# A change to a kernel

A Trainium2 kernel in raw Bass. Each change is traced through the code before it is run; then its result is given, and at the end why.

## The inputs

From the reference program:

~~~python
D_MODEL = 1024
BATCH = 1
SEQ = 1024
DEPTH = 1
N_MIXERS = 2
N_ATTN_LAYERS = (DEPTH + N_MIXERS - 1) // N_MIXERS
N_SSM_LAYERS = DEPTH // N_MIXERS
ATTN_HEAD_DIM = 64
ATTN_HEADS = D_MODEL // ATTN_HEAD_DIM
Q_BLOCK = 128
SSM_EXPAND = 2
SSM_D_INNER = SSM_EXPAND * D_MODEL
SSM_HEAD_DIM = 64
SSM_HEADS = SSM_D_INNER // SSM_HEAD_DIM
SSM_GROUPS = 8
SSM_STATE = 128
SSM_CONV = 4
SSM_CHUNK = 128
SSM_XBC = SSM_D_INNER + 2 * SSM_GROUPS * SSM_STATE
FFN_DIM = 2816
FFN_CONV = 3
PLE_DIM = 256
LN_EPS = 1e-5
RMS_EPS = 1e-5
DEEPNORM_ALPHA = (2 * DEPTH) ** 0.25
DEEPNORM_BETA = (8 * DEPTH) ** -0.25
RET_HEADS = 4
RET_HEAD_DIM = D_MODEL // 2 // RET_HEADS
RET_WIDTH = RET_HEADS * RET_HEAD_DIM
RET_CHUNK = 128
DN_HEADS = 4
DN_HEAD_DIM = D_MODEL // 2 // DN_HEADS
DN_WIDTH = DN_HEADS * DN_HEAD_DIM
DN_CHUNK = 64
CONV_WIDTH = 4
ROPE_THETA = 10000.0
N_GROUPS = 4
EXPERTS_PER_GROUP = 8
N_EXPERTS = N_GROUPS * EXPERTS_PER_GROUP
TOP_K = 2
D_EXPERT = D_MODEL // 2
N_MOD = 6
def setup_inputs(seed=0):
    out = dict(first_inputs(seed))
    for name, value in second_inputs(seed + 1).items():
        if name != "x":
            out[name + "_2"] = value
    return out
def setup_inputs(seed=0):
    import zlib
    import numpy as np
    out = dict(_drawn_inputs(seed))
    spreads = {}
    factors = {'ffn_conv_b': 3.982,
     'ple_b_gate': 8.0,
     'norm1_w_2': 3.395,
     'dn_norm_w_2': 6.807,
     'norm2_w_2': 2.821,
     'b_group_2': 8.701,
     'b_expert_2': 8.0,
     'final_norm_w_2': 26.423}
    for name, (base, spread) in spreads.items():
        noise = np.random.default_rng([zlib.crc32(name.encode()), seed]).standard_normal(out[name].shape)
        drawn = base * np.exp(spread * noise) if base else spread * noise
        out[name] = __import__('jax').numpy.asarray(drawn.astype(out[name].dtype))
    for name, factor in factors.items():
        out[name] = (out[name] * factor).astype(out[name].dtype)
    return out
~~~

## The kernel

This version passes the check below. Parts that the changes do not touch are left out, as marked.

~~~python
import itertools
from contextlib import ExitStack
import numpy as np
import concourse.bass as bass
from concourse import mybir
F32 = mybir.dt.float32
F32R = mybir.dt.float32r
BF16 = mybir.dt.bfloat16
I32 = mybir.dt.int32
U32 = mybir.dt.uint32
ALU = mybir.AluOpType
ACT = mybir.ActivationFunctionType
AX_X = mybir.AxisListType.X
ds = bass.ds
P = 128
T = 1024
D = 1024
TT = T // P
DT = D // P
HALF = 512
NH = D // HALF
# ... lines 22 to 31 left out
MHD = 128
MW = MH * MHD
QKV = 3 * MW // P
N_MOD = 6
GROUPS = 4
PER_GROUP = 8
EXPERTS = GROUPS * PER_GROUP
# ... lines 39 to 50 stand in the diff
FIXED = 3
OTHERS = EXPERTS - FIXED
STRIDE = 18
HT = DE // P
UPS = DT
# ... lines 56 to 62 left out
def group(pe, out, operands):
    last = len(operands) - 1
    for n, (stationary, moving) in enumerate(operands):
        ins = pe.matmul(out, stationary, moving, start=(n == 0), stop=(n == last))
    return ins
def split_group(pe, out, operands, start=True, stop=True):
    last = 3 * len(operands) - 1
# ... lines 70 to 79 left out
def thin_group(pe, out, w, xT, tiles):
    cols, chunk = P // tiles, T // tiles
# ... lines 82 to 90 left out
V_LOW, VT_LOW, Q_HIGH, K_HIGH, V_HIGH, VT_HIGH, Q_LOW, K_LOW = range(8)
GROUP_SIZE = (4, 1, 4, 4, 4, 1, 4, 4)
GROUP_AT = (0,) + tuple(itertools.accumulate(GROUP_SIZE))
# ... lines 94 to 96 left out
def stage_attention(nc, d, m):
    with ExitStack() as ctx:
        def sb(name, shape, dt=F32):
            return ctx.enter_context(nc.sbuf_tensor(name, shape, dt))
# ... lines 101 to 140 left out
        ps = m.ps
# ... lines 142 to 223 left out
        def _(pe):
            def product(s, h, k, bank):
                cols = slice(h * HALF, (h + 1) * HALF)
# ... lines 227 to 230 left out
            def piece(u, n):
                p, g = u // TT, PIECE_GROUP[n]
                part = n - GROUP_AT[g]
# ... lines 234 to 238 left out
                else:
                    of, j, h = (p, -1, int(g == V_HIGH)) if g in (V_LOW, V_HIGH) else qk_of(p, g)
# ... lines 241 to 245 left out
            def scores(u):
# ... lines 247 to 255 left out
                for b in range((width + HALF - 1) // HALF):
                    cols = slice(b * HALF, min(width, (b + 1) * HALF))
# ... lines 258 to 431 left out
        def _(act):
# ... lines 433 to 435 left out
            def fill_copy(u, n):
# ... lines 437 to 446 left out
                else:
                    of, j, h = qk_of(p, g)
# ... lines 449 to 495 left out
            for u in range(UNITS):
                p, t = u // TT, u % TT
                ends = [n for n in pieces(u) if n + 1 in GROUP_AT]
                late = u % TT in (0, 4)
# ... lines 500 to 514 left out
        ins = pe.transpose(ps[:, bank + k // 4, (k % 4) * P:(k % 4 + 1) * P], rows[:, k * P:(k + 1) * P],
                           ident)
# ... lines 517 to 570 left out
def stage_attention_out(nc, d, m):
    with ExitStack() as ctx:
        def sb(name, shape, dt=F32):
            return ctx.enter_context(nc.sbuf_tensor(name, shape, dt))
# ... lines 575 to 581 left out
        x_turned, high_done, low_done = sem("ao_x_turned"), sem("x1_high_done"), sem("x1_low_done")
        spilled = sem("ao_x1_spilled")
        ps = m.ps
# ... lines 585 to 614 left out
        def _(dve):
            def low(t):
# ... lines 617 to 660 left out
def stage_ffn_up(nc, d, m):
    with ExitStack() as ctx:
        def sb(name, shape, dt=F32):
            return ctx.enter_context(nc.sbuf_tensor(name, shape, dt))
# ... lines 665 to 671 left out
        gate = sb("ffn_gate", [P, 2, T])
# ... lines 673 to 676 left out
        ps = m.ps
# ... lines 678 to 715 left out
        def _(act):
            act.wait_ge(taps_loaded, 32)
            with act.Fori(0, FT // 2) as i:
                for s in range(2):
# ... lines 720 to 722 left out
                    act.activation(conv[:, s, :], g_of(s), ACT.Identity, bias=bias[:, ds(c, 1)],
                                   scale=taps[:, ds(c, 1), TAPS - 1]).then_inc(tap2, 1)
                    act.wait_ge(tap0, c + 1)
                    act.wait_ge(gated[s], i)
                    act.activation(gate[:, s, :], conv[:, s, :], ACT.Gelu).then_inc(gelued, 1)
        @block.vector
        def _(dve):
            dve.wait_ge(taps_loaded, 32)
            with dve.Fori(0, FT // 2) as i:
                for s in range(2):
                    c = 2 * i + s
                    dve.wait_ge(tap2, c + 1)
                    dve.scalar_tensor_tensor(conv[:, s, 1:T], g_of(s)[:, 0:T - 1], taps[:, ds(c, 1), 1],
                                             conv[:, s, 1:T], ALU.mult, ALU.add).then_inc(tap1, 1)
                    dve.wait_ge(tap1, c + 1)
                    dve.scalar_tensor_tensor(conv[:, s, 2:T], g_of(s)[:, 0:T - 2], taps[:, ds(c, 1), 0],
# ... lines 739 to 741 left out
                    dve.tensor_tensor(m.hT[:, ds(c, 1), :].rearrange("p c t -> p (c t)"), gate[:, s, :], u_of(s),
                                      ALU.mult).then_inc(gated[s], 1)
# ... lines 744 to 752 stand in the diff
        self.w, self.wp, self.pT, self.bg, self.z, self.c, self.wa, self.nw, self.square = m.ple_tiles
        self.loaded = [sem(f"ple_loaded{n}") for n in range(NH)]
# ... lines 755 to 766 left out
    def load_rows(self, sp):
        sp.dma_start(self.c[:], self.d["c"]).then_inc(self.c_loaded, 16)
        sp.dma_start(self.bg[:], self.d["ple_b_gate"].partition_broadcast(P)).then_inc(self.rows_loaded, 16)
    def load_gate(self, sp, n):
        sp.dma_start(self.w[:, n], self.d["ple_w_gate"][n]).then_inc(self.loaded[n], 16)
    def load_modulation(self, sp):
# ... lines 773 to 775 left out
        sp.dma_start(self.m.mod[0:1, :], self.d["b_ada"].partition_broadcast(1)).then_inc(self.b_loaded, 16)
        for n in range(N_MOD):
            load(0, n)
        sp.dma_start(self.nw[:, 0, :], self.d["norm1_w"].partition_broadcast(P)).then_inc(self.norm_w_loaded, 16)
        sp.dma_start(self.nw[:, 1, :], self.d["norm2_w"].partition_broadcast(P)).then_inc(self.norm_w_loaded, 16)
# ... lines 781 to 786 left out
    def on_tensor(self, pe, turn, turned_out):
        def spread_mod(j):
# ... lines 789 to 791 left out
            pe.matmul(self.ps[:, 6 + j % 2, :], self.m.ones[:], self.m.mod[:, j * HALF:(j + 1) * HALF],
                      start=True, stop=True).then_inc(self.mod_summed, 1)
        for t in range(TT):
            rows = slice(t * P, (t + 1) * P)
            for n in range(NH):
# ... lines 797 to 803 stand in the diff
                elif TT // 2 <= i < TT:
                    turn(i)
                if late == 0:
# ... lines 807 to 811 left out
                elif n == 0:
# ... lines 813 to 815 left out
                group(pe, self.ps[:, b, :], [(self.m.xT[:, k, rows], self.w[:, n, k, :]) for k in range(DT)])
# ... lines 817 to 825 left out
    def on_scalar(self, act, turn_out):
        act.wait_ge(self.c_loaded, 16)
        act.activation(self.c[:], self.c[:], ACT.Silu).then_inc(self.c_silu, 1)
# ... lines 829 to 836 left out
            act.activation(self.square[:], self.m.res[:, t, :], ACT.Square, accum_out=self.m.norm1_ss[:, t:t + 1]
                           ).then_inc(self.squared, 1)
# ... lines 839 to 845 stand in the diff
            act.wait_ge(self.biased, i + 1)
            act.activation(self.z[:, i % 2], self.z[:, i % 2], ACT.Sigmoid).then_inc(self.gated, 1)
            if late >= 0:
                mod_copy(late + 2)
# ... lines 850 to 852 left out
    def on_vector(self, dve):
# ... lines 854 to 870 left out
        for i in range(NH * TT):
            t, n = i // NH, i % NH
            b = 2 * (i % self.SLOTS_PLE)
            cols = slice(n * HALF, (n + 1) * HALF)
# ... lines 875 to 877 left out
                norm_scale(1)
            dve.wait_ge(self.summed, i + 1)
# ... lines 880 to 886 stand in the diff
            dve.tensor_tensor(self.z[:, i % 2], self.z[:, i % 2], self.ps[:, b + 1, :], ALU.mult).then_inc(self.scaled, 1)
            dve.wait_ge(self.scaled, i + 1)
            dve.tensor_tensor(self.m.res[:, t, cols], self.m.res[:, t, cols], self.z[:, i % 2], ALU.add
                              ).then_inc(self.added, 1)
def stage_ffn_down_and_input(nc, d, m):
    with ExitStack() as ctx:
        def sb(name, shape, dt=F32):
            return ctx.enter_context(nc.sbuf_tensor(name, shape, dt))
# ... lines 895 to 906 left out
        x_turned, x_turned_out = sem("x2_turned"), sem("x2_turned_out")
        x1_loaded = sem("down_x1_loaded")
        ps = m.ps
# ... lines 910 to 913 left out
        def feature_read(eng, k):
            eng.wait_ge(h_split[k % 2], PAIRS + k // 2 + 1)
        def over_features(eng, body, between=None):
            pairs = FT // 2
            for half in range(2):
                before = half * pairs
# ... lines 920 to 937 left out
        def _(sp):
            def load(half, s, k, before, first, last):
                if isinstance(before, int) and before == 0:
                    return
                sp.wait_ge(w_split[s], before)
                sp.dma_start(w[:, s], d["ffn_w_down"][at(k)].rearrange("a p n -> p (a n)")
                             ).then_inc(loaded[s], 16)
            sp.dma_start(norm.g[:], d["ln_ffn_g"].partition_broadcast(P)).then_inc(g_loaded, 16)
            sp.dma_start(norm.b[:], d["ln_ffn_b"].partition_broadcast(P)).then_inc(g_loaded, 16)
# ... lines 947 to 964 left out
        def _(act):
            def high(half, s, k, before, first, last):
# ... lines 967 to 992 left out
        def _(pool):
            def low(half, s, k, before, first, last):
# ... lines 995 to 1003 left out
        def _(pe):
            def multiply(half, s, k, before, first, last):
                pe.wait_ge(h_split[s], before + 1)
                pe.wait_ge(w_split[s], before + 1)
                for t in range(BACK):
                    for n in range(NH):
                        if first and half:
                            pe.wait_ge(added, NH * t + n + 1)
                        c, cols = slice(t * P, (t + 1) * P), slice(n * HALF, (n + 1) * HALF)
# ... lines 1013 to 1029 left out
        def _(dve):
            def low(half, s, k, before, first, last):
# ... lines 1032 to 1069 left out
        def sb(name, shape, dt=F32):
            return ctx.enter_context(nc.sbuf_tensor(name, shape, dt))
# ... lines 1072 to 1121 left out
ROW_CHUNKS = 3
def stage_project_rows(nc, d, m):
    with ExitStack() as ctx:
        def sb(name, shape, dt=F32):
            return ctx.enter_context(nc.sbuf_tensor(name, shape, dt))
# ... lines 1127 to 1136 left out
        rows = sb("dn_rows", [P, 2, MH])
# ... lines 1138 to 1151 left out
        ps = m.ps
        shape = [P, TT, MH]
        N = TT * MH
        STEPS = ROW_CHUNKS * DT
# ... lines 1156 to 1186 left out
        def _(pe):
            def tile(s, t):
# ... lines 1189 to 1191 left out
                part = slice(t * P, (t + 1) * P)
# ... lines 1193 to 1356 left out
        def sb(name, shape, dt=F32):
            return ctx.enter_context(nc.sbuf_tensor(name, shape, dt))
# ... lines 1359 to 1362 left out
        tables, kdecay = m.ret_tables, m.ret_kdecay
# ... lines 1364 to 1384 left out
        cols_summed, tap3, tapped, silued = (sem("rc_" + n) for n in (
            "cols_summed", "tap3", "tapped", "silued"))
        squared, picked, rooting, rooted, inverted, stored = (sem("l2_" + n) for n in (
            "squared", "picked", "rooting", "rooted", "inverted", "stored"))
        spread_loaded = [sem("l2_spread_loaded0"), sem("l2_spread_loaded1")]
        normed = sem("l2_normed")
        ps = m.ps
# ... lines 1392 to 1599 left out
def stage_delta(nc, d, m):
    with ExitStack() as ctx:
        def sb(name, shape, dt=F32):
            return ctx.enter_context(nc.sbuf_tensor(name, shape, dt))
# ... lines 1604 to 1627 left out
        masked, y_sum, y_out, w_sum, x_sum, w_done, x_done = (two("dn_" + n) for n in (
            "masked", "y_sum", "y_out", "w_sum", "x_sum", "w_done", "x_done"))
# ... lines 1630 to 1638 left out
        ps = m.ps
# ... lines 1640 to 1642 left out
        PIECES_PER_PAIR = 2 * GATE_CHUNKS * TT // CHUNK_PAIRS
# ... lines 1644 to 1885 left out
        def _(pe):
            def gate_piece(i, n):
                g, part = n // 2 + PIECES_PER_PAIR // 2 * i, n % 2
# ... lines 1889 to 2003 left out
def stage_mix_out_and_norm(nc, d, m):
    with ExitStack() as ctx:
        def sb(name, shape, dt=F32):
            return ctx.enter_context(nc.sbuf_tensor(name, shape, dt))
        def sem(name):
            return nc.alloc_semaphore(name)
        LATE = (TT - 2, TT - 1)
# ... lines 2011 to 2014 left out
        part = sb("mix_part", [P, 2, HALF])
# ... lines 2016 to 2029 left out
        ps = m.ps
# ... lines 2031 to 2114 left out
        def _(dve):
# ... lines 2116 to 2132 left out
            late = m.d_inv[:, LATE[0]:, :]
            dve.wait_ge(squared, 2)
            dve.tensor_scalar(late, late, 1.0 / MHD, EPS, ALU.mult, ALU.add).then_inc(meaned, 1)
            dve.wait_ge(rooted, 1)
            dve.reciprocal(late, late).then_inc(inverted, 1)
# ... lines 2138 to 2144 left out
            for j, t in enumerate(LATE):
                gate = m.mixed[:, t, MW:2 * MW]
# ... lines 2147 to 2149 left out
            for i in range(NH * TT):
                t, n = i // NH, i % NH
                cols = slice(n * HALF, (n + 1) * HALF)
# ... lines 2153 to 2170 left out
def stage_route(nc, d, m):
    with ExitStack() as ctx:
        def sb(name, shape, dt=F32):
            return ctx.enter_context(nc.sbuf_tensor(name, shape, dt))
# ... lines 2175 to 2191 left out
        hot = sb("hot", [P, TOP, TT, EXPERTS])
# ... lines 2193 to 2198 left out
        number, moved, first, own_key, own_blocks, rank, turn, seat = (
            sb("expert_" + n, [EXPERTS, 1]) for n in (
                "number", "moved", "first", "own_key", "own_blocks", "rank", "turn", "seat"))
        seats = sb("expert_seats", [EXPERTS, EXPERTS])
        before = sb("blocks_before", [EXPERTS, EXPERTS])
# ... lines 2204 to 2210 stand in the diff
        token = sb("slot_token_f", [P, STEPS])
        slot_block = sb("slot_block", [P, TOP, TT])
        slot_row = sb("slot_row", [P, TOP, TT])
        at_row = sb("at_row", [P, TOP, TT, P], F32R)
        at_block = sb("at_block", [P, TOP, TT, STEPS], F32R)
# ... lines 2216 to 2221 left out
        seats_ready, seats_summed, before_ready, before_summed, ended_summed, half_ready, half_summed = (
            sem("route_" + n) for n in ("seats_ready", "seats_summed", "before_ready", "before_summed",
                                        "ended_summed", "half_ready", "half_summed"))
        ps = m.ps
        block = ctx.enter_context(nc.Block())
        @block.sync
        def _(sp):
            def load_up(e):
                for n in range(UPS):
# ... lines 2231 to 2233 left out
            def load_down(e):
                for k in range(HT):
                    if e:
                        sp.wait_ge(m.down_loaded[k], 16 * e)
# ... lines 2238 to 2246 stand in the diff
                load_up(e)
                if e == 1:
                    load_down(1)
        @block.tensor
        def _(pe):
            pe.wait_ge(loaded, 80)
            thin_group(pe, ps[:, 0, :], w, m.xT, NH).then_inc(cols_summed, 1)
            pe.wait_ge(cols_out, 1)
            for q in range(HALF // P):
                ins = pe.transpose(ps[:, 4, q * P:(q + 1) * P], log_cols[:, q * P:(q + 1) * P], m.ident[:])
# ... lines 2257 to 2260 left out
            pe.matmul(ps[:, 2, 0:TT * EXPERTS], m.ones[:], flat, start=True, stop=True).then_inc(ranked, 1)
            few = slice(0, EXPERTS)
            pe.wait_ge(seats_ready, 1)
            pe.matmul(ps[:, 5, few], m.ones[few, :], seats[:], start=True, stop=True).then_inc(seats_summed, 1)
            pe.wait_ge(before_ready, 1)
            pe.matmul(ps[:, 6, few], m.ones[few, :], before[:], start=True, stop=True).then_inc(before_summed, 1)
            pe.matmul(ps[:, 7, 0:2 * EXPERTS], m.ones[few, :], by_seat[:].rearrange("p c e -> p (c e)"),
                      start=True, stop=True).then_inc(ended_summed, 1)
            for j in range(TOP):
                pe.wait_ge(blocks_marked, j + 1)
                pe.wait_ge(rows_marked, j + 1)
                for t in range(TT):
                    ins = pe.matmul(ps[:, 3, 0:STEPS], at_row[:, j, t, :], at_block[:, j, t, :],
# ... lines 2274 to 2280 stand in the diff
        @block.scalar
        def _(act):
# ... lines 2283 to 2289 left out
        def _(dve):
            done = 0
            def then(ins):
                nonlocal done
                done += 1
                ins.then_inc(step, 1)
                dve.wait_ge(step, done)
# ... lines 2297 to 2367 left out
            dve.tensor_scalar(seats[:], diagonal, seat[:], None, ALU.mult).then_inc(seats_ready, 1)
# ... lines 2369 to 2386 left out
            for j in range(TOP):
                then(dve.tensor_tensor(at_block[:, j], row(iota[:, 0:STEPS], STEPS), along(slot_block[:, j, :], STEPS),
                                       ALU.is_equal))
                dve.tensor_tensor(at_block[:, j], at_block[:, j], along(ids[:], STEPS), ALU.mult
# ... lines 2391 to 2394 left out
            dve.wait_ge(ended_summed, 1)
            end = ps[:, 7, EXPERTS:2 * EXPERTS]
# ... lines 2397 to 2415 stand in the diff
            return ctx.enter_context(nc.sbuf_tensor(name, shape, dt))
        def sem(name):
            return nc.alloc_semaphore(name)
        ring = sb("moe_ring", [P, COPIES, D])
# ... lines 2420 to 2427 stand in the diff
        raw_up, raw_down, gate2 = m.raw_up, m.raw_down, m.gate2
        up_loaded, down_loaded = m.up_loaded, m.down_loaded
        indexed, up_used, down_used = (sem("moe_" + n) for n in ("indexed", "up_used", "down_used"))
        gathered = m.gathered
# ... lines 2432 to 2443 stand in the diff
            last = eng.value_load(m.last_pair[0:1, 0:1], min_val=STEPS_MIN - 1, max_val=STEPS - 1)
            body(0)
            with eng.Fori(1, last + 1) as i:
                body(i)
            return last
        def earlier(eng, sem, value):
# ... lines 2450 to 2467 stand in the diff
                if n in UP_BY[by]:
                    eng.wait_ge(up_loaded[n], 16 * expert + 16)
                    wait_up_slot(eng, h, s, n)
                    copy(ring[:, up_slot(s, n)], raw_up[:, ds(expert % UP_RING, 1), n].rearrange("p a n -> p (a n)")
                         ).then_inc(up_copied[by], 1)
        def copy_down(eng, copy, by, h, s, expert, end=False):
            for k in DOWN_BY[by]:
                eng.wait_ge(down_loaded[k], 16 * expert + 16)
                if end:
                    eng.wait_ge(up_used, 8 * h + k + 5)
                else:
                    eng.wait_ge(up_used, 8 * h + k + 9)
                copy(ring[:, down_slot(s, k)], raw_down[:, ds(expert % DOWN_RING, 1), k].rearrange("p a n -> p (a n)")
                     ).then_inc(down_copied[by], 1)
# ... lines 2482 to 2488 stand in the diff
                    done, value = copied(UP_BY, up_copied, n, last)
                    sp.wait_ge(done, value)
                    sp.wait_ge(up_loaded[n], 16 * seat)
                    sp.dma_start(raw_up[:, seat % UP_RING, n],
                                 d["w13"][ds(expert, 1), :, n].rearrange("a p n -> p (a n)")).then_inc(up_loaded[n], 16)
            def load_down(seat, expert):
                if seat >= DOWN_RING:
                    last = last_of(seat - DOWN_RING)
                for k in range(HT):
                    if seat >= DOWN_RING:
                        done, value = copied(DOWN_BY, down_copied, k, last)
                        sp.wait_ge(done, value)
                    sp.wait_ge(down_loaded[k], 16 * seat)
                    sp.dma_start(raw_down[:, seat % DOWN_RING, k],
                                 d["w2"][ds(expert, 1), :, k].rearrange("a p n -> p (a n)")).then_inc(down_loaded[k], 16)
# ... lines 2504 to 2509 left out
            last = last_of(free)
# ... lines 2511 to 2515 left out
        def _(pool):
            def gather(i, nth):
                pool.tensor_copy(index[:], m.slot_token[:, ds(i, 1)]).then_inc(indexed, 1)
                pool.wait_ge(indexed, nth)
                pool.tensor_tensor(spare[:], m.ident[:, 0:1], m.ident[:, 1:2], ALU.add)
                pool.indirect_dma_start(x[:], None, d["h2_rows"],
                                        bass.IndirectOffsetOnAxis(ap=index[:], axis=0),
                                        bounds_check=T - 1, oob_is_err=False).then_inc(gathered, 16)
            pool.indirect_dma_start(x[:], None, d["h2_rows"],
# ... lines 2525 to 2537 stand in the diff
                pe.wait_ge(gathered, 16 * i + 16)
# ... lines 2539 to 2551 stand in the diff
                pe.wait_ge(hid_out, h + 1)
                pe.wait_ge(y_out, h + 1)
                for k in range(HT):
                    done, value = copied(DOWN_BY, down_copied, k, h)
# ... lines 2556 to 2600 stand in the diff
                act.activation(hidT[:].rearrange("p k n -> p (k n)"), ps[:, 6, 0:HT * ROWS], ACT.Copy
# ... lines 2602 to 2675 stand in the diff
            return ctx.enter_context(nc.sbuf_tensor(name, shape, dt))
        def sem(name):
            return nc.alloc_semaphore(name)
        DEEP = 4
        y = [[sb(f"y{j}{s}", [P, D]) for s in range(DEEP)] for j in range(TOP)]
# ... lines 2681 to 2685 left out
        gathered = [sem(f"fin_gathered{s}") for s in range(DEEP)]
        loaded, first, gated, added, squared, meaned, rooted, inverted, normed, stored = (
# ... lines 2688 to 2691 left out
        def _(pool):
            for t in range(TT):
# ... lines 2694 to 2696 left out
                for j in range(TOP):
                    pool.indirect_dma_start(y[j][s][:], None, d["y_rows"],
                                            bass.IndirectOffsetOnAxis(ap=m.slot[:, j, t:t + 1], axis=0)
                                            ).then_inc(gathered[s], 16)
# ... lines 2701 to 2724 left out
        def _(act):
            def weigh(t):
                act.wait_ge(gathered[t % DEEP], 16 * TOP * (t // DEEP + 1))
# ... lines 2728 to 2741 left out
        def _(sp):
            sp.dma_start(w[:], d["final_norm_w"].partition_broadcast(P)).then_inc(loaded, 16)
            for t in range(TT):
                sp.wait_ge(normed, t + 1)
                sp.dma_start(out[:, t, :], m.res[:, t, :]).then_inc(stored, 16)
            sp.wait_ge(stored, 16 * TT)
# ... lines 2748 to 2750 left out
def retention_tables():
# ... lines 2752 to 2758 left out
    tables = np.stack([decay, qdecay, sdecay]).transpose(2, 0, 1, 3).reshape(P, 3, MW)
# ... lines 2760 to 2771 left out
def build_program(nc, d, out):
    with ExitStack() as ctx:
        m = Memory()
        m.ps = ctx.enter_context(nc.psum_tensor("ps", [P, 8, HALF], F32))
        m.consts = ctx.enter_context(nc.sbuf_tensor("consts", [P, P * len(CONSTS)], F32))
        m.consts_loaded = ctx.enter_context(nc.semaphore("consts_loaded"))
        m.ident, m.ones, m.upto, m.before, m.ahead = (
            m.consts[:, n * P:(n + 1) * P] for n in range(len(CONSTS)))
        def sb(stack, name, shape, dt=F32, side=None):
            return stack.enter_context(nc.sbuf_tensor(name, shape, dt, side=side))
# ... lines 2782 to 2787 left out
def first_block(nc, d, m, sb, ctx):
# ... lines 2789 to 2811 left out
    with ExitStack() as s1:
# ... lines 2813 to 2815 left out
        m.down_loaded = [s1.enter_context(nc.semaphore(f"down_loaded{s}")) for s in range(2)]
# ... lines 2817 to 2821 left out
        m.xT = sb(ctx, "xT", [P, DT, T], F32, "right")
# ... lines 2823 to 2829 left out
def route_tables(m, sb, stack, of=""):
# ... lines 2831 to 2852 left out
def second_block(nc, d, m, sb, out, ctx):
    ahead = ExitStack()
    with ExitStack() as s1:
# ... lines 2856 to 2882 left out
        m.d_inv = sb(s1, "d_inv", [P, TT, MH])
        m.dn_norm_w = sb(s1, "dn_norm_w", [P, MHD])
# ... lines 2885 to 2887 left out
        m.mix_loaded = [s1.enter_context(nc.semaphore(f"mix_loaded{n}")) for n in range(NH)]
        with nc.cleanup_on_exit():
            stage_delta(nc, d, m)
        m.mod = sb(s1, "mod", [P, 3 * D], F32, "right")
        m.route_loaded = ctx.enter_context(nc.semaphore("route_loaded"))
        with nc.cleanup_on_exit():
            stage_mix_out_and_norm(nc, d, m)
# ... lines 2895 to 2909 stand in the diff
        m.up_loaded = [nc.alloc_semaphore(f"moe_up_loaded{n}") for n in range(UPS)]
        m.down_loaded = [nc.alloc_semaphore(f"moe_down_loaded{k}") for k in range(HT)]
# ... lines 2912 to 2936 left out
def kernel(**inputs):
# ... lines 2938 to 2941 left out
    tables, kdecay = retention_tables()
# ... lines 2943 to 2994 left out
    d["y_rows"] = nc.dram_tensor("y_rows", (STEPS * P, D), F32, kind="Internal").ap()
# ... lines 2996 to 2998 left out
    d["mod_row"] = nc.dram_tensor("mod_row", (1, N_MOD * D), F32, kind="Internal").ap()
# ... lines 3000 to 3005 left out
~~~

## The check

Each version is built for the chip and then run in the instruction-level simulator with its race detector on. The run must end, and the outputs must be finite and agree with the reference within bounds. A version can fail by a data race, a semaphore race, a deadlock, NaN or inf, wrong values, a read of memory that it has not written, or a refusal by the build. The simulator fills memory that was never written with NaN and refuses most reads of bytes that still belong to an earlier tile.

## Change 1, to the kernel above

~~~diff
--- before.py
+++ after.py
@@ -39,12 +39,14 @@
 TOP = 2
 DE = 512
 LEVELS = 7
-ROWS = 64
-HALVES = (TOP * T - EXPERTS) // ROWS + EXPERTS
-HALVES += HALVES % 2
-STEPS = HALVES // 2
-STEPS_MIN = EXPERTS // 2
+ROWS = 32
 COPIES = 8
+LANES = P // ROWS
+LANE = 2 * DE // LANES
+PIECES = (TOP * T - EXPERTS) // ROWS + EXPERTS
+PIECES += -PIECES % LANES
+STEPS = PIECES // LANES
+STEPS_MIN = TOP * T // P
 UP_RING = 3
 DOWN_RING = 3
 UNUSED = float(T)
@@ -744,9 +746,9 @@
 class PerLayerInput:
     STEPS = DT * N_MOD
     PER_HALF = 4
-    ADA_HALVES = STEPS // PER_HALF
+    ADA_PIECES = STEPS // PER_HALF
     MOD_CHUNKS = N_MOD * NH
-    PER_LATE_HALF = MOD_CHUNKS // (NH * TT - ADA_HALVES)
+    PER_LATE_HALF = MOD_CHUNKS // (NH * TT - ADA_PIECES)
     SLOTS_PLE = 3
     def __init__(self, d, m, sem):
         self.d, self.m, self.ps = d, m, m.ps
@@ -797,7 +799,7 @@
                 i = NH * t + n
                 b = 2 * (i % self.SLOTS_PLE)
                 cols = slice(n * HALF, (n + 1) * HALF)
-                late = self.PER_LATE_HALF * (i - self.ADA_HALVES)
+                late = self.PER_LATE_HALF * (i - self.ADA_PIECES)
                 if i < 2:
                     turn(2 * i)
                     turn(2 * i + 1)
@@ -839,7 +841,7 @@
         for i in range(NH * TT):
             if TT // 2 <= i < TT:
                 turn_out(i)
-            late = self.PER_LATE_HALF * (i - self.ADA_HALVES)
+            late = self.PER_LATE_HALF * (i - self.ADA_PIECES)
             if late >= 0:
                 mod_copy(late)
                 mod_copy(late + 1)
@@ -880,7 +882,7 @@
             if i >= 2:
                 dve.wait_ge(self.added, i - 1)
             dve.tensor_tensor(self.z[:, i % 2], self.ps[:, b, :], self.bg[:, cols], ALU.add).then_inc(self.biased, 1)
-            if i < self.ADA_HALVES:
+            if i < self.ADA_PIECES:
                 for j in range(self.PER_HALF * i, self.PER_HALF * (i + 1)):
                     ada_product(j)
             dve.wait_ge(self.gated, i + 1)
@@ -2204,7 +2206,7 @@
         by_seat = sb("by_seat", [EXPERTS, 2, EXPERTS])
         ended = sb("seats_ended", [P, EXPERTS])
         half_seat = sb("half_seat", [P, 1])
-        half_seats = sb("half_seats", [P, HALVES])
+        half_seats = sb("half_seats", [P, PIECES])
         row_number = sb("row_number", [P, 1])
         slot_f = sb("slot_f", [P, TOP, TT])
         last_f = sb("last_step_f", [P, 1])
@@ -2238,9 +2240,9 @@
                     sp.dma_start(m.raw_down[:, e, k], d["w2"][e, :, k]).then_inc(m.down_loaded[k], 16)
             load_up(0)
             load_down(0)
-            for h in range(NH):
-                sp.dma_start(m.gate2[h * ROWS:(h + 1) * ROWS, :],
-                             d["mod_row"][0, 5 * D + h * HALF:5 * D + (h + 1) * HALF].partition_broadcast(ROWS)
+            for lane in range(LANES):
+                sp.dma_start(m.gate2[lane * ROWS:(lane + 1) * ROWS, :],
+                             d["mod_row"][0, 5 * D + lane * LANE:5 * D + (lane + 1) * LANE].partition_broadcast(ROWS)
                              ).then_inc(m.gate2_loaded, 16)
             sp.wait_ge(cols_summed, 1)
             for e in range(1, UP_RING):
@@ -2274,7 +2276,7 @@
                                     start=j == 0 and t == 0, stop=j == TOP - 1 and t == TT - 1)
             ins.then_inc(tabled, 1)
             pe.wait_ge(half_ready, 1)
-            pe.matmul(ps[:, 5, 0:HALVES], m.ones[:], half_seats[:], start=True, stop=True).then_inc(half_summed, 1)
+            pe.matmul(ps[:, 5, 0:PIECES], m.ones[:], half_seats[:], start=True, stop=True).then_inc(half_summed, 1)
         @block.gpsimd
         def _(pool):
             pool.memset(m.x_rows[:], 0.0)
@@ -2397,19 +2399,20 @@
             then(dve.tensor_scalar(ended[:], end, row_number[:], None, ALU.is_le))
             then(dve.tensor_reduce(half_seat[:], ended[:], AX_X, ALU.add))
             then(dve.tensor_scalar(half_seat[:], half_seat[:], EXPERTS - 1.0, None, ALU.min))
-            dve.tensor_scalar(half_seats[:], m.ident[:, 0:HALVES], half_seat[:], None, ALU.mult
+            dve.tensor_scalar(half_seats[:], m.ident[:, 0:PIECES], half_seat[:], None, ALU.mult
                               ).then_inc(half_ready, 1)
             dve.tensor_copy(m.seated[:], ps[:, 7, few])
             dve.tensor_scalar(m.last_half[:], end, 1.0, None, ALU.subtract)
-            then(dve.tensor_scalar(last_f[:], end[:, EXPERTS - 1:EXPERTS], 0.5, 0.25 - 1.0, ALU.mult, ALU.add))
+            then(dve.tensor_scalar(last_f[:], end[:, EXPERTS - 1:EXPERTS], 1.0 / LANES, -1.0 / LANES - 0.5 + 0.5 / LANES, ALU.mult, ALU.add))
             then(dve.tensor_scalar(last_f[:], last_f[:], ROUND, ROUND, ALU.add, ALU.subtract))
             dve.tensor_copy(m.last_pair[:], last_f[:])
             dve.wait_ge(tabled, 1)
             then(dve.tensor_scalar(token[:], ps[:, 3, 0:STEPS], UNUSED, None, ALU.add))
             dve.tensor_copy(m.first_index[:], token[:, 0:1])
-            dve.tensor_copy(m.slot_token[:], token[:])
+            dve.memset(m.slot_token[:, STEPS:], T)
+            dve.tensor_copy(m.slot_token[:, 0:STEPS], token[:])
             dve.wait_ge(half_summed, 1)
-            dve.tensor_copy(m.owner[:], ps[:, 5, 0:HALVES])
+            dve.tensor_copy(m.owner[:], ps[:, 5, 0:PIECES])
 def stage_experts(nc, d, m):
     with ExitStack() as ctx:
         def sb(name, shape, dt=F32):
@@ -2420,8 +2423,8 @@
         x = m.x_rows
         xT = sb("moe_xT", [P, DT, P])
         hid_tile = sb("moe_hid", [P, DE])
-        hidT = sb("moe_hidT", [P, HT, ROWS])
-        y = [sb("moe_y0", [P, HALF]), sb("moe_y1", [P, HALF])]
+        hidT = sb("moe_hidT", [P, HT // 2, 2 * ROWS])
+        y = [sb("moe_y0", [P, LANE]), sb("moe_y1", [P, LANE])]
         spare = sb("moe_spare", [P, 1])
         opened = sb("moe_opened", [P, 3])
         index = sb("slot_index", [P, 1], U32)
@@ -2432,12 +2435,15 @@
         stored = [sem("moe_stored0"), sem("moe_stored1")]
         x_turned, x_out, silued, hid_done, hid_turned, hid_out, y_out = (
             sem("moe_" + n) for n in ("x_turned", "x_out", "silued", "hid_done", "hid_turned", "hid_out", "y_out"))
-        UP_BY = {"act": (1, 3, 5), "dve": (0, 2, 4, 6, 7)}
-        DOWN_BY = {"act": (0, 2), "dve": (1, 3)}
+        UP_BY = {"act": (1, 3, 5), "dve": (0, 2, 4, 6), "pool": (7,)}
+        DOWN_BY = {"act": (1,), "dve": (0, 2), "pool": (3,)}
         up_copied = {by: sem("moe_up_copied_" + by) for by in UP_BY}
         down_copied = {by: sem("moe_down_copied_" + by) for by in DOWN_BY}
-        low, high = slice(0, ROWS), slice(ROWS, P)
-        hid = hid_tile[high]
+        low, high = slice(0, P // 2), slice(P // 2, P)
+        lanes = [slice(lane * ROWS, (lane + 1) * ROWS) for lane in range(LANES)]
+        columns = [slice(lane * LANE, (lane + 1) * LANE) for lane in range(LANES)]
+        hid = hid_tile[high, 0:LANE]
+        STORED = 16 * LANES
         ps = m.ps
         block = ctx.enter_context(nc.Block())
         def over_pairs(eng, body):
@@ -2450,18 +2456,27 @@
             if not isinstance(value, int) or value > 0:
                 eng.wait_ge(sem, value)
         def up_slot(s, n):
-            return (HT * s + n) % COPIES
+            return (HT * (s % 2) + n) % COPIES
         def down_slot(s, k):
-            return (HT * (1 - s) + k) % COPIES
+            return (HT * (1 - s % 2) + k) % COPIES
         def copied(tables, sems, piece, h):
-            by = "act" if piece in tables["act"] else "dve"
+            by = next(by for by in tables if piece in tables[by])
             return sems[by], len(tables[by]) * h + tables[by].index(piece) + 1
         def owner_of(eng, h):
             return eng.value_load(m.owner[0:1, ds(h, 1)], min_val=0, max_val=EXPERTS - 1)
+        def owners_of(eng, i):
+            h = LANES * i
+            owners = {s: owner_of(eng, h + s) for s in range(LANES)}
+            if not isinstance(i, int):
+                owners[-1] = owner_of(eng, h - 1)
+            return owners
         def wait_up_slot(eng, h, s, n):
             if n < HT:
                 earlier(eng, up_used, 8 * h + n - 3)
-            elif not (isinstance(h, int) and h < 2):
+            elif isinstance(h, int) and h < 2:
+                if h == 1:
+                    eng.wait_ge(up_used, n - 3)
+            else:
                 eng.wait_ge(down_used, 4 * h + n - 11)
         def copy_up(eng, copy, by, h, s, expert, pieces):
             for n in pieces:
@@ -2482,7 +2497,7 @@
         @block.sync
         def _(sp):
             def last_of(seat):
-                return sp.value_load(m.last_half[0:1, seat:seat + 1], min_val=0, max_val=HALVES - 1)
+                return sp.value_load(m.last_half[0:1, seat:seat + 1], min_val=0, max_val=PIECES - 1)
             def load_up(seat, expert):
                 last = last_of(seat - UP_RING)
                 for n in range(UPS):
@@ -2525,13 +2540,22 @@
                                     bass.IndirectOffsetOnAxis(ap=m.first_index[:], axis=0),
                                     bounds_check=T - 1, oob_is_err=False).then_inc(gathered, 16)
             def step(i):
-                if not isinstance(i, int):
-                    pool.wait_ge(x_turned, i)
-                    gather(i, i)
+                inner = not isinstance(i, int)
+                owners = owners_of(pool, i)
+                for s in range(LANES):
+                    h = LANES * i + s
+                    copy_up(pool, pool.tensor_copy, "pool", h, s, owners[s], range(UPS))
+                    if s == 1:
+                        pool.wait_ge(x_turned, i + 1)
+                        gather(i + 1, i + 1)
+                    if inner or s:
+                        copy_down(pool, pool.tensor_copy, "pool", h - 1, s - 1, owners[s - 1])
             last = over_pairs(pool, step)
-            pool.wait_ge(gathered, 16 * last + 16)
+            h = LANES * last + LANES - 1
+            copy_down(pool, pool.tensor_copy, "pool", h, LANES - 1, owner_of(pool, h), end=True)
+            pool.wait_ge(gathered, 16 * last + 32)
             for s in range(2):
-                pool.wait_ge(stored[s], 32 * last + 48)
+                pool.wait_ge(stored[s], STORED * (LANES // 2) * last + STORED * (LANES // 2) + 16)
         @block.tensor
         def _(pe):
             def turn_x(i):
@@ -2539,13 +2563,13 @@
                 earlier(pe, x_out, i)
                 turn_tile(pe, ps, 0, x[:], m.ident[:]).then_inc(x_turned, 1)
             def multiply_up(h, s):
-                rows = slice(s * ROWS, (s + 1) * ROWS)
+                rows = lanes[s]
                 earlier(pe, hid_done, h - 1)
                 for n in range(UPS):
                     done, value = copied(UP_BY, up_copied, n, h)
                     pe.wait_ge(done, value)
-                    for lane, to in enumerate((low, high)):
-                        ins = pe.matmul(ps[to, 2 + s, :], xT[:, n, rows], ring[:, up_slot(s, n), lane * DE:(lane + 1) * DE],
+                    for to, cols in zip(lanes, columns):
+                        ins = pe.matmul(ps[to, 2 + s % 2, 0:LANE], xT[:, n, rows], ring[:, up_slot(s, n), cols],
                                         start=n == 0, stop=n == UPS - 1)
                     ins.then_inc(up_used, 1)
             def multiply_down(h, s, turned_next=True):
@@ -2556,45 +2580,50 @@
                     pe.wait_ge(done, value)
                     if k == HT - 1 and turned_next:
                         pe.wait_ge(hid_done, h + 2)
-                    for lane, to in enumerate((low, high)):
-                        ins = pe.matmul(ps[to, 4 + s, :], hidT[:, k, :],
-                                        ring[:, down_slot(s, k), lane * HALF:(lane + 1) * HALF],
+                    part = hidT[:, k % 2, k // 2 * ROWS:(k // 2 + 1) * ROWS]
+                    for to, cols in zip(lanes, columns):
+                        ins = pe.matmul(ps[to, 4 + s % 2, 0:LANE], part, ring[:, down_slot(s, k), cols],
                                         start=k == 0, stop=k == HT - 1)
                     ins.then_inc(down_used, 1)
             def turn_hidden():
-                for k in range(HT):
-                    ins = pe.transpose(ps[:, 6, k * ROWS:(k + 1) * ROWS], hid[:, k * P:(k + 1) * P], m.ident[high, high])
+                for k in range(HT // 2):
+                    ins = pe.transpose(ps[:, 6, k * 2 * ROWS:(k + 1) * 2 * ROWS], hid[:, k * P:(k + 1) * P],
+                                       m.ident[high, high])
                 ins.then_inc(hid_turned, 1)
             def step(i):
-                h = 2 * i
+                h = LANES * i
+                inner = not isinstance(i, int)
                 turn_x(i)
-                if not isinstance(i, int):
-                    multiply_down(h - 2, 0)
+                if inner:
+                    multiply_down(h - 2, LANES - 2)
                     turn_hidden()
                 pe.wait_ge(x_out, i + 1)
-                multiply_up(h, 0)
-                if not isinstance(i, int):
-                    multiply_down(h - 1, 1)
-                else:
-                    pe.wait_ge(hid_done, 1)
-                turn_hidden()
-                multiply_up(h + 1, 1)
+                for s in range(LANES):
+                    multiply_up(h + s, s)
+                    if s == LANES - 1:
+                        break
+                    if inner or s:
+                        multiply_down(h + s - 1, s - 1)
+                    else:
+                        pe.wait_ge(hid_done, 1)
+                    turn_hidden()
             last = over_pairs(pe, step)
-            multiply_down(2 * last, 0)
+            h = LANES * last + LANES - 1
+            multiply_down(h - 1, LANES - 2)
             turn_hidden()
-            multiply_down(2 * last + 1, 1, turned_next=False)
+            multiply_down(h, LANES - 1, turned_next=False)
         @block.scalar
         def _(act):
             def copy(out, in_):
                 return act.activation(out, in_, ACT.Copy)
             def turned_x(i):
                 act.wait_ge(x_turned, i + 1)
-                earlier(act, up_used, 16 * i)
+                earlier(act, up_used, 8 * LANES * i)
                 act.activation(xT[:], two_banks(ps, 0), ACT.Copy).then_inc(x_out, 1)
             def gate(h, s):
                 act.wait_ge(up_used, 8 * h + 8)
                 earlier(act, hid_turned, h)
-                act.activation(hid, ps[low, 2 + s, :], ACT.Silu).then_inc(silued, 1)
+                act.activation(hid, ps[low, 2 + s % 2, 0:LANE], ACT.Silu).then_inc(silued, 1)
             def turned_hidden(h):
                 act.wait_ge(hid_turned, h + 1)
                 earlier(act, down_used, 4 * h)
@@ -2602,74 +2631,63 @@
                                ).then_inc(hid_out, 1)
             def store(h, s):
                 act.wait_ge(y_out, h + 3)
-                for lane, of in enumerate((low, high)):
-                    act.dma_start(d["y_rows"][ds(h * ROWS, ROWS), lane * HALF:(lane + 1) * HALF], y[s][of]
-                                  ).then_inc(stored[s], 16)
+                for of, cols in zip(lanes, columns):
+                    act.dma_start(d["y_rows"][ds(h * ROWS, ROWS), cols], y[s % 2][of]).then_inc(stored[s % 2], 16)
             def step(i):
-                h = 2 * i
                 inner = not isinstance(i, int)
-                before = owner_of(act, h - 1) if inner else None
-                now, after = owner_of(act, h), owner_of(act, h + 1)
-                copy_up(act, copy, "act", h, 0, now, range(HT))
-                if inner:
-                    gate(h - 1, 1)
-                turned_x(i)
-                copy_up(act, copy, "act", h, 0, now, range(HT, UPS))
-                if inner:
-                    turned_hidden(h - 1)
-                    store(h - 2, 0)
-                    copy_down(act, copy, "act", h - 1, 1, before)
-                copy_up(act, copy, "act", h + 1, 1, after, range(HT))
-                gate(h, 0)
-                copy_up(act, copy, "act", h + 1, 1, after, range(HT, UPS))
-                turned_hidden(h)
-                if inner:
-                    store(h - 1, 1)
-                copy_down(act, copy, "act", h, 0, now)
+                owners = owners_of(act, i)
+                for s in range(LANES):
+                    h = LANES * i + s
+                    copy_up(act, copy, "act", h, s, owners[s], range(HT))
+                    if inner or s:
+                        gate(h - 1, s - 1)
+                    if s == 0:
+                        turned_x(i)
+                    copy_up(act, copy, "act", h, s, owners[s], range(HT, UPS))
+                    if inner or s:
+                        turned_hidden(h - 1)
+                        if inner or s > 1:
+                            store(h - 2, s - 2)
+                        copy_down(act, copy, "act", h - 1, s - 1, owners[s - 1])
             last = over_pairs(act, step)
-            h = 2 * last + 1
-            gate(h, 1)
+            h, s = LANES * last + LANES - 1, LANES - 1
+            gate(h, s)
             turned_hidden(h)
-            store(h - 1, 0)
-            copy_down(act, copy, "act", h, 1, owner_of(act, h), end=True)
-            store(h, 1)
+            store(h - 1, s - 1)
+            copy_down(act, copy, "act", h, s, owner_of(act, h), end=True)
+            store(h, s)
         @block.vector
         def _(dve):
             def gate(h, s):
                 dve.wait_ge(silued, h + 1)
-                dve.tensor_tensor(hid, hid, ps[high, 2 + s, :], ALU.mult).then_inc(hid_done, 1)
+                dve.tensor_tensor(hid, hid, ps[high, 2 + s % 2, 0:LANE], ALU.mult).then_inc(hid_done, 1)
             def copy_out(h, s):
                 dve.wait_ge(down_used, 4 * h + 4)
-                dve.wait_ge(stored[s], 16 * (h - s) + 16)
-                dve.tensor_tensor(y[s][:], ps[:, 4 + s, :], gate2[:], ALU.mult).then_inc(y_out, 1)
+                dve.wait_ge(stored[s % 2], STORED // 2 * (h - s % 2) + 16)
+                dve.tensor_tensor(y[s % 2][:], ps[:, 4 + s % 2, 0:LANE], gate2[:], ALU.mult).then_inc(y_out, 1)
             def step(i):
-                h = 2 * i
                 inner = not isinstance(i, int)
-                before = owner_of(dve, h - 1) if inner else None
-                now, after = owner_of(dve, h), owner_of(dve, h + 1)
-                copy_up(dve, dve.tensor_copy, "dve", h, 0, now, range(HT))
-                if inner:
-                    gate(h - 1, 1)
-                copy_up(dve, dve.tensor_copy, "dve", h, 0, now, range(HT, UPS))
-                if inner:
-                    copy_out(h - 2, 0)
-                    copy_down(dve, dve.tensor_copy, "dve", h - 1, 1, before)
-                copy_up(dve, dve.tensor_copy, "dve", h + 1, 1, after, range(HT))
-                gate(h, 0)
-                copy_up(dve, dve.tensor_copy, "dve", h + 1, 1, after, range(HT, UPS))
-                if inner:
-                    copy_out(h - 1, 1)
-                copy_down(dve, dve.tensor_copy, "dve", h, 0, now)
+                owners = owners_of(dve, i)
+                for s in range(LANES):
+                    h = LANES * i + s
+                    copy_up(dve, dve.tensor_copy, "dve", h, s, owners[s], range(HT))
+                    if inner or s:
+                        gate(h - 1, s - 1)
+                    copy_up(dve, dve.tensor_copy, "dve", h, s, owners[s], range(HT, UPS))
+                    if inner or s > 1:
+                        copy_out(h - 2, s - 2)
+                    if inner or s:
+                        copy_down(dve, dve.tensor_copy, "dve", h - 1, s - 1, owners[s - 1])
             for s in range(2):
                 dve.memset(opened[:, s:s + 1], 0.0).then_inc(stored[s], 16)
             dve.memset(opened[:, 2:3], 0.0).then_inc(y_out, 2)
-            dve.wait_ge(m.gate2_loaded, 32)
+            dve.wait_ge(m.gate2_loaded, 16 * LANES)
             last = over_pairs(dve, step)
-            h = 2 * last + 1
-            gate(h, 1)
-            copy_out(h - 1, 0)
-            copy_down(dve, dve.tensor_copy, "dve", h, 1, owner_of(dve, h), end=True)
-            copy_out(h, 1)
+            h, s = LANES * last + LANES - 1, LANES - 1
+            gate(h, s)
+            copy_out(h - 1, s - 1)
+            copy_down(dve, dve.tensor_copy, "dve", h, s, owner_of(dve, h), end=True)
+            copy_out(h, s)
 def stage_final(nc, d, m, out):
     with ExitStack() as ctx:
         def sb(name, shape, dt=F32):
@@ -2895,15 +2913,15 @@
     with ExitStack() as s1:
         m.gate = sb(s1, "gate", [P, TOP, TT])
         m.slot = sb(s1, "slot", [P, TOP, TT], U32)
-        m.owner = sb(s1, "owner", [P, HALVES], I32)
+        m.owner = sb(s1, "owner", [P, PIECES], I32)
         m.x_rows = sb(s1, "moe_x", [P, D])
         m.first_index = sb(s1, "first_index", [P, 1], U32)
         m.gathered = nc.alloc_semaphore("moe_gathered")
         m.seated = sb(s1, "seated", [P, EXPERTS], I32)
         m.last_half = sb(s1, "last_half", [P, EXPERTS], I32)
         m.last_pair = sb(s1, "last_pair", [P, 1], I32)
-        m.slot_token = sb(s1, "slot_token", [P, STEPS], U32)
-        m.gate2 = sb(s1, "gate2", [P, HALF])
+        m.slot_token = sb(s1, "slot_token", [P, STEPS + 1], U32)
+        m.gate2 = sb(s1, "gate2", [P, LANE])
         m.gate2_loaded = nc.alloc_semaphore("gate2_loaded")
         sb(s1, "moe_ring_kept", [P, ((UP_RING - 2) * UPS + DOWN_RING * HT) * D], F32, "right")
         m.res_back = [nc.alloc_semaphore(f"res_back{t}") for t in range(TT)]
~~~

### Trace

1. Inventory, hunk by hunk.
- Constants: `ROWS` 64→32, `LANES`=4, `LANE`=256. `PIECES`=2016/32+32=95, rounded to 96. `STEPS`=24, `STEPS_MIN`=16.
- `PerLayerInput`: `ADA_HALVES` is renamed in four hunks.
- Route: `half_seats` and `ps[:, 5, 0:PIECES]` are 96 wide; `gate2` is loaded in four lanes; the `last_f` formula, `slot_token` column 24 and `owner` change.
- Experts tiles: `hidT`, `y`, `hid`. The ring copies gain a "pool" share: up piece 7, down piece 3.
- Slots and waits: `s % 2`, `owners_of`, `wait_up_slot`.
- Pool step copies, gathers one step ahead and waits for new final counts.
- PE, Activation and Vector steps loop over four pieces; `stored` counts use `STORED`=64.
- Allocations: `owner`, `slot_token`, `gate2`.

2. Rename. Does an old name survive? `ADA_HALVES` had one definition and its printed uses all changed; `PER_LATE_HALF` follows. The value is 48//4=12 either way.

3. Sizes. `m.ident[:, 0:96]` fits 128 columns, and 96 fp32 fit a PSUM bank. `y_rows` has 24·128=3072=96·32 rows. With 2048 assignments and 32 experts the pieces number at most 95. They number at least 64, so `last` runs from 15 to 23, matching `STEPS_MIN - 1` and `STEPS - 1`.

4. `last_f`. With total E the value is E/4−0.25−0.5+0.125 = (E−1)/4−0.375. For E−1=4q+r the fractions are −0.375, −0.125, 0.125 and 0.375, so every case rounds to q. The constants are exact binary fractions. Surplus pieces, up to three, take owner 31 through the `EXPERTS - 1.0` minimum and so have valid weights.

5. `gate2`. Lane l holds columns 256l..256l+255 on partitions 32l..32l+31. Four DMAs give 64, and Vector waits for `16 * LANES`.

6. Up product. Output quadrant l holds columns 256l of the 1024. Silu input `ps[low, ..., 0:LANE]` covers features 0..511 and `high` the other half, both with 64 partitions. Four `start=True` matmuls share a bank, but the Trainium skill's PSUM page says a zero region is bank × written quadrants, so each 32-row output clears only its own. Outputs at 0, 32, 64 and 96 are the legal column tiles. The increment is on the fourth matmul, and matmuls complete in order.

7. Hidden transpose. `hid[64+32a+r, c]` is feature 256a+c. Transpose k puts feature 256a+128k+p at column 64k+32a+r. `hidT[:, k % 2, k // 2 * ROWS...]` for chunk 2a+k reads exactly that. The copy of `HT * ROWS`=128 columns fills `[P, 2, 64]`. Identity `[high, high]` is 64×64, as K=64 needs.

8. Ring slots. Let A be slots 0..3 and B slots 4..7. PE consumption, for even h: up(h) A,B; down(h−1) A; up(h+1) B,A; down(h) B. Negative s: `(-1) % 2` is 1, so `down_slot(-1, k)` is k, right for an odd piece.
- up(h) low replaces up(h−1) high: 8(h−1)+n+5 = `8 * h + n - 3`, correct.
- up(h) high replaces down(h−2): 4(h−2)+n−3 = `4 * h + n - 11`, correct.
- down(h) replaces up(h+1) low: 8h+k+9, correct; at the end it is up(h) high, 8h+k+5, correct.

9. Does Pool overwrite early at h=1? Slot (4+7)%8=3 was filled for up(0) n=3. The old code skipped that wait, and Pool has no gate before it. The added `eng.wait_ge(up_used, n - 3)` asks for 4, exactly the use of n=3.

10. Copy counts. `copied` gives 1·h+0+1 for Pool, 3h+index+1 for Activation up and 4h+index+1 for Vector up. Down lists have 1, 2 and 1 entries. PE and SP both use this function, so SP cannot reload `raw_up[..., 7]` before Pool's copy.

11. PE order. Trip 0: up0, turn0, up1, down0, turn1, up2, down1, turn2, up3. Trip 1: turn_x, down2, turn3, up4, down3, turn4, up5, and so on. Tail for last=23: down94, turn95, down95. Bank 2+h%2 is guarded by `hid_done` h−1, bank 4+h%2 by `y_out` h+1 (two are pre-counted). Bank 6 is guarded by `hid_out`, since down(h) waits for h+1 before turn(h+1).

12. Can the engines deadlock? At piece h:
- Activation copies up low, gates h−1, copies high (needs down(h−2)), turns hidden, stores h−2 and copies down h−1.
- PE down(h−2) at k=3 waits `hid_done` h, whose gate precedes the high copies on both engines.
- Pool copies up(h,7) after down_used 4h−4; its own down copy of h−2 was made in the previous pass.
- Pool's down(h−1,3) waits up_used 8h+4, which of the pieces of up(h) needs only the low ones, already copied.
No cycle closes.

13. Gather. Pool at s=1 of step i waits `x_turned` i+1, then gathers i+1. That wait protects both `x` and `index`, because turn_x(i) waited for gather i. Column i+1 is at most 24, inside 25. Column 24 is written by `dve.memset(m.slot_token[:, STEPS:], T)`, and index 1024 exceeds the bound T−1 with `oob_is_err=False`. Increments total 16·(last+2), equal to the final `16 * last + 32`. `indexed` i+1 matches nth.

14. `xT`. `turned_x(i)` waits up_used 32i, all earlier up products. PE turns x(i) after up(4i−1) and the gather was requested a step earlier, so the wait can be met.

15. `stored`. Each parity gets 64 per piece after an initial 16. `copy_out(h)` waits 32(h−h%2)+16, which is every earlier store of that parity. No later store on that semaphore can be in flight, since it needs this copy's `y_out`. At the end, 128·last+128+16 equals 128·(last+1)+16. The DMA page's warning on shared counts is met, as the full sum is always required.

16. Pool operands. `tensor_copy` goes SBUF to SBUF, legal for that engine. `owner` was written by Vector in the previous stage. `owners_of` loads five values per trip of the `Fori` loop; the Trainium skill does not say how many registers there are.

17. Unseen parts: the slot arithmetic in 2297 to 2367 and SP's tail in 2504 to 2515 are left out, so whether they assume 64 rows or only two copying engines cannot be checked. Space shrinks apart from small tables.

18. Weighing. No printed line yields a fault. The riskiest new access is Pool's copy of up piece 7 for h=1 into slot 3, closed by `eng.wait_ge(up_used, n - 3)`. Next is the extra gather, closed by the memset column. The remaining risk is in the unseen lines and register count. The forecast is a pass.

Verdict before the run: it passes the check (chance of passing: 79 in 100).

### Result

The version passed the check.

## Why change 1 passed

A near version failed with a data race:

~~~text
RaceCondition: Single-core race (core 0)
WRITE(moe_ring) without proper synchronization with prior op WRITE(moe_ring) which is Activation instruction #886, but this WRITE is only synchronized with Activation instructions through #884.
Prior Instruction I-20069 : ACT Activation out=[dt.float32@moe_ring_set+3072:[[8192, 128], [1, 1024]]] in=[dt.float32@moe_raw_up_set:R[Activation_tmp_20067][[24576, 128], [1, 1024]], 0, 1, 0] func=ActivationFunctionType.Copy  update:S[moe_up_copied_act]++1
[cut]
~~~

From that version to this one:

~~~diff
--- before.py
+++ after.py
@@ -2474,5 +2474,8 @@
             if n < HT:
                 earlier(eng, up_used, 8 * h + n - 3)
-            elif not (isinstance(h, int) and h < 2):
+            elif isinstance(h, int) and h < 2:
+                if h == 1:
+                    eng.wait_ge(up_used, n - 3)
+            else:
                 eng.wait_ge(down_used, 4 * h + n - 11)
         def copy_up(eng, copy, by, h, s, expert, pieces):
~~~

The weakest place is Pool's new share of the ring copies. `up_slot` puts piece 7 of h=1 in slot (4+7)%8=3, where piece 3 of h=0 lies, copied by Activation because `UP_BY["act"]` is `(1, 3, 5)`.

In the near version `elif not (isinstance(h, int) and h < 2)` gives this copy no slot wait. Pool's own `up_loaded` wait concerns the source, not the ring. The message names an Activation write at `moe_ring_set+3072`, which is slot 3·1024, updating `moe_up_copied_act`, and a later unordered write. The later instruction is cut off; it is likely Pool's piece 7.

Now `eng.wait_ge(up_used, n - 3)` asks for 4. PE raises `up_used` to 4 after its piece-3 products, and it waited for Activation's copy first. Both the earlier write and its reads are thus ordered before Pool's write.

The skipped wait also stands in the passing kernel before the change. There Vector copied piece 7, after `gate(h, 0)`, which waits for `silued`; Activation raises that only after `up_used` reaches 8. Pool has no such gate. The deciding rule, that a reused slot needs a wait covering its earlier accesses, is shown by the code and the message. Harm on a chip from the near version is likely, not run.

The trace in hindsight. The forecast was right. Step 9 decided it: it found slot 3, the missing Pool gate and the value 4. Steps 8, 13 and 15 recount correctly: `4 * h + n - 11`, 16·(last+2) and 128·last+144. Step 17 rested on left-out lines (slot arithmetic, the end of SP's program) and step 16 left the register count open; the result settles both for the build and simulator only.

To carry over. When a copy into a shared ring moves to another engine, check the first trips where the slot wait is skipped: the old engine may have been ordered only by its own earlier waits, which the new engine lacks.
